# Two-layer transformer trunk: differential and dense attention, gated convolution FFN

A Trainium2 kernel in Tile, and a series of changes to it. Each change is traced through the code, then its result is given.

The kernel runs two layers of attention and feed-forward over 256 rows, held as two row tiles of 128. Each op is recorded in `Plan` with an engine, a cost, read and written keys and a priority; `plan.issue()` then emits every op after all of its recorded dependencies, so priorities choose only among ready ops. A `Buf` stands for a tile of a tagged ring: each of its ops also depends on the recorded users of the tile `bufs` places earlier in that ring. Weights stream from DRAM through `raw`, are split into `whi` and `wlo`, and `mm3` accumulates three matmuls per product in a PSUM bank. ScalarE, VectorE and GpSimd do norms, softmax, convolution and gating, and `finish` adds the last sums to `xs` and stores `out`.

## The inputs

The reference program's inputs, by name, type and shape:

~~~text
x: float32 [1, 256, 1024]
ln_attn_g: float32 [2, 1024]
w_in: float32 [2, 1024, 3072]
qk_norm_g: float32 [2, 4, 64]
diff_lambda: float32 [2, 4, 64]
diff_subln_g: float32 [2, 128]
w_out: float32 [2, 1024, 1024]
ln_ffn_g: float32 [2, 1024]
w_up: float32 [2, 1024, 5632]
conv_w: float32 [2, 3, 5632]
conv_b: float32 [2, 5632]
w_down: float32 [2, 2816, 1024]
rel_bias: float32 [32, 12]
~~~

## The kernel

This version passes the check below.

~~~python
import heapq
import math
from contextlib import ExitStack
import numpy as np
import concourse.bass as bass
import concourse.tile as tile
from concourse import mybir
from concourse._compat import with_exitstack
F32 = mybir.dt.float32
F32R = mybir.dt.float32r
BF16 = mybir.dt.bfloat16
I32 = mybir.dt.int32
AF = mybir.ActivationFunctionType
OP = mybir.AluOpType
AX = mybir.AxisListType
DEPTH = 2
S = 256
D = 1024
KD = D // 128
FF = 2816
NJ = FF // 128
EPS = 1e-6
NEG = -1.0e30
LOWEST = -3.0e38
PART = 1024
RAWS = 5
RING = 7
EBUFS = 3
HIDS = 6
LAG = 2
HOLD = 4
LEAD = 18
HOPS = {("PE", "PE"): 0, ("PE", "Activation"): 197, ("PE", "DVE"): 196, ("Activation", "PE"): 200,
        ("Activation", "Activation"): 150, ("Activation", "DVE"): 150, ("Activation", "Pool"): 61, ("DVE", "PE"): 240,
        ("DVE", "Activation"): 128, ("DVE", "DVE"): 125, ("DVE", "Pool"): 155, ("Pool", "Pool"): 89}
SLACK = 0
HEAT = 6
FILL = 4
FPRI = -0.9
TPRI = 1.5
FIRST = -100
CHUNKS = (1, 0, 4, 3, 2, 5)
GAIN_OF = {0: 0, 1: 1, 3: 2, 4: 3}
URGENT = -1
LOOK = 64
FINE = 4
XPRI = 0.5
ROWPRI = 2.5
PATIENCE = 0.7
OUT_HOLD = 4
ENGINES = ("PE", "Activation", "DVE", "Pool", "SP")
class Buf:
    def __init__(self, plan, pool, tag, shape, dtype, bufs):
        ring = plan.rings.setdefault(tag, [])
        self.before = ring[-bufs] if len(ring) >= bufs else None
        ring.append(self)
        self.make = lambda: pool.tile(shape, dtype, name=tag, tag=tag, bufs=bufs)
        self.tile = None
        self.users = []
    def __call__(self):
        if self.tile is None:
            self.tile = self.make()
        return self.tile
class Plan:
    def __init__(self):
        self.ops = []
        self.rings = {}
        self.writer = {}
        self.readers = {}
        self.tick = 0
    def op(self, eng, cost, fn, r=(), w=(), pri=None, after=(), lat=0):
        i = len(self.ops)
        deps = set(after)
        for k in list(r) + list(w):
            if k in self.writer:
                deps.add(self.writer[k])
            b = k[0]
            if isinstance(b, Buf):
                if b.before is not None:
                    deps.update(b.before.users)
                b.users.append(i)
        for k in w:
            deps.update(self.readers.get(k, ()))
        for k in r:
            self.readers.setdefault(k, []).append(i)
        for k in w:
            self.writer[k] = i
            self.readers[k] = []
        deps.discard(i)
        self.ops.append((eng, cost, fn, deps, self.tick if pri is None else pri, lat))
        return i
    def issue(self):
        n = len(self.ops)
        left = [len(o[3]) for o in self.ops]
        users = [[] for _ in range(n)]
        for i, o in enumerate(self.ops):
            for d in o[3]:
                users[d].append(i)
        ready_at = [0.0] * n
        waiting = {e: [] for e in ENGINES}
        ready = {e: [] for e in ENGINES}
        free = {e: 0.0 for e in ENGINES}
        for i in range(n):
            if not left[i]:
                heapq.heappush(waiting[self.ops[i][0]], (0.0, i))
        issued = 0
        while issued < n:
            best = None
            for e in ENGINES:
                if ready[e]:
                    t = free[e]
                elif waiting[e]:
                    t = max(free[e], waiting[e][0][0])
                else:
                    continue
                if best is None or t < best[0]:
                    best = (t, e)
            t, e = best
            while waiting[e] and waiting[e][0][0] <= t:
                _, i = heapq.heappop(waiting[e])
                heapq.heappush(ready[e], (self.ops[i][4], i))
            p, i = heapq.heappop(ready[e])
            if p > URGENT and waiting[e]:
                soon = [w for w in waiting[e][:LOOK] if self.ops[w[1]][4] <= URGENT]
                if soon and min(soon)[0] < t + PATIENCE * self.ops[i][1]:
                    heapq.heappush(ready[e], (p, i))
                    t, i = min(soon)
                    waiting[e].remove((t, i))
                    heapq.heapify(waiting[e])
            eng, cost, fn, _, _, lat = self.ops[i]
            fn()
            issued += 1
            free[e] = t + cost
            for u in users[i]:
                gap = lat + HOPS.get((e, self.ops[u][0]), 60) + SLACK * (e != self.ops[u][0])
                ready_at[u] = max(ready_at[u], t + cost + gap)
                left[u] -= 1
                if not left[u]:
                    heapq.heappush(waiting[self.ops[u][0]], (ready_at[u], u))
@with_exitstack
def trunk_kernel(ctx: ExitStack, tc: tile.TileContext, x, xt, wi, wo, wu, wd, ln_c, ln_g, qk_g, lam_v, sub_g,
                 cw, cb, tables, maskrow, out):
    nc = tc.nc
    pe, act, dve, pool = nc.tensor, nc.scalar, nc.vector, nc.gpsimd
    consts = ctx.enter_context(tc.tile_pool(name="consts", bufs=1))
    wpool = ctx.enter_context(tc.tile_pool(name="weights", bufs=1))
    work = ctx.enter_context(tc.tile_pool(name="work", bufs=2))
    psum = ctx.enter_context(tc.tile_pool(name="psum", bufs=1, space=bass.MemoryType.PSUM))
    ctx.enter_context(tc.manual_schedule(engines={getattr(mybir.EngineType, e) for e in ENGINES}))
    plan = Plan()
    op = plan.op
    def sb(tag, shape, bufs, dtype=F32, home=None):
        return Buf(plan, home or work, tag, shape, dtype, bufs)
    def bank(tag):
        return Buf(plan, psum, tag, [128, 512], F32, {"acc": 4, "lg": 2, "tp": 2}[tag])
    def c_act(n, accum=0):
        return 70 + 0.83 * n + 93 * accum
    def c_dve(n):
        return 75 + 1.04 * n
    def c_stt(n):
        return 130 + 1.04 * n
    parts = []
    for l in range(DEPTH):
        parts += [("in", l, i) for i in range(24)]
        parts += [("out", l, i) for i in range(8)]
        for j in range(NJ + LAG):
            if j < NJ:
                parts += [("up", l, 2 * j), ("up", l, 2 * j + 1)]
            if j >= LAG:
                parts.append(("down", l, j - LAG))
    src = {"in": wi, "out": wo, "up": wu, "down": wd}
    split = {}
    state = {"part": 0}
    def emit_part():
        m = state["part"]
        kind, l, i = parts[m]
        state["part"] += 1
        raw = sb("raw", [128, PART], RAWS, home=wpool)
        hi = sb("whi", [128, PART], RING, F32R, wpool)
        lo = sb("wlo", [128, PART], RING, F32R, wpool)
        pri = plan.tick - LEAD
        op("SP", 1460, lambda: nc.sync.dma_start(raw(), src[kind][l, i]), w=[(raw, 0)], pri=m, lat=2000)
        steps = 2 if m < FINE else 1
        for z in range(steps):
            o = slice(z * PART // steps, (z + 1) * PART // steps)
            n = PART // steps
            halves = (z,) if steps == 2 else (0, 1)
            op("Activation", c_act(n) + 25, lambda o=o: act.copy(hi()[:, o], raw()[:, o]), r=[(raw, 0)],
               w=[(hi, h) for h in halves], pri=pri)
            op("DVE", c_dve(n), lambda o=o: dve.tensor_sub(lo()[:, o], raw()[:, o], hi()[:, o].bitcast(F32)),
               r=[(raw, 0)] + [(hi, h) for h in halves], w=[(lo, h) for h in halves], pri=pri)
        split[parts[m]] = (hi, lo)
    def weights(kind, l, i):
        while (kind, l, i) not in split:
            emit_part()
        return split[kind, l, i]
    def mm3(out, n, left, right, first, last):
        lh, lhk, ll, llk, rh, rhk, rl, rlk = *left, *right
        cost = 3 + 0.4167 * n
        o = out[0]
        op("PE", cost, lambda: pe.matmul(o(), lh(), rh(), start=first, stop=False), r=lhk + rhk, w=[out[1]])
        op("PE", cost, lambda: pe.matmul(o(), lh(), rl(), start=False, stop=False), r=lhk + rlk, w=[out[1]])
        op("PE", cost, lambda: pe.matmul(o(), ll(), rh(), start=False, stop=last), r=llk + rhk, w=[out[1]])
    xs = consts.tile([128, 2, D], F32, name="xs")
    ident = consts.tile([128, 128], F32, name="ident")
    mhalf = consts.tile([128, 8], F32, name="mhalf")
    bias = consts.tile([128, 12, S], F32, name="bias")
    qkg = consts.tile([128, DEPTH, 4], F32, name="qkg")
    sg = consts.tile([128, DEPTH], F32, name="sg")
    cwt = consts.tile([128, DEPTH, 3, 2, NJ], F32, name="cwt")
    cbt = consts.tile([128, DEPTH, 2, NJ], F32, name="cbt")
    lamv = consts.tile([128, DEPTH], F32, name="lamv")
    gcol = consts.tile([128, KD], F32, name="gcol")
    rl = consts.tile([32, 396], F32, name="rl")
    funcs = {"warm": consts.tile([128, 2], F32, name="warm"), AF.Exp: [], AF.Silu: []}
    def change_table(old, new, pri):
        t = funcs["warm"][:, 0:1]
        funcs[new].append(op("Activation", 1400, lambda: act.activation(t, t, new), after=funcs[old], pri=pri))
        funcs[old].clear()
    def load_x(t):
        h = sb("ln_h", [128, D], 2)
        if t:
            op("SP", 1460, lambda: nc.sync.dma_start(h(), xt[t]), w=[(h, 0), (h, 1)], pri=XPRI, lat=2000)
        else:
            op("SP", 750, lambda: nc.sync.dma_start(gcol, ln_c), w=[("gcol",)], pri=-3, lat=2000)
            for n in range(2):
                c = slice(n * 512, (n + 1) * 512)
                op("SP", 730, lambda c=c: nc.sync.dma_start(h()[:, c], xt[t][:, c]), w=[(h, n)], pri=-2, lat=2000)
            op("SP", 250, lambda: nc.sync.dma_start(rl, tables), w=[("rl",)], pri=-1, lat=2000)
        op("SP", 1460, lambda: nc.sync.dma_start(xs[:, t, :], x[t]), w=[("xs", t, 0), ("xs", t, 1)],
           pri=ROWPRI + t, lat=2000)
        return h
    def first_consts():
        io = consts.tile([128, 128], I32, name="io")
        warm = funcs["warm"]
        heat = consts.tile([128, 256], BF16, name="heat")
        op("Pool", 300, lambda: pool.iota(io, pattern=[[1, 128]], base=0, channel_multiplier=-1), w=[("io",)],
           pri=URGENT)
        def sets():
            dve.memset(heat, 0.0)
            dve.memset(mhalf, -0.5)
            dve.memset(warm, 1.0)
        op("DVE", 300, sets, w=[("sets",), ("mhalf",)], pri=URGENT)
        op("DVE", 135, lambda: dve.tensor_scalar(ident, io, 0.0, None, op0=OP.is_equal), r=[("io",)],
           w=[("ident",)], pri=URGENT)
        op("Activation", 1400, lambda: act.activation(warm[:, 0:1], warm[:, 0:1], AF.Exp), r=[("sets",)], pri=URGENT)
        op("Pool", 464, lambda: pool.tensor_tensor(warm[:, 1:2], warm[:, 1:2], mhalf[:, 0:1], op=OP.pow),
           r=[("sets",)], pri=URGENT)
        hp = bank("lg")
        def warm_up(n):
            for _ in range(n):
                pe.matmul(hp()[:, :256], heat[:, :128], heat, start=True, stop=True)
        op("PE", 213 * 2 * HEAT, lambda: warm_up(2 * HEAT), r=[("sets",)], w=[(hp, 0)], pri=URGENT)
        for _ in range(FILL):
            op("PE", 213, lambda: warm_up(1), r=[("sets",)], w=[(hp, 0)], pri=FPRI)
    def load_gain(i):
        b = sb("lng", [128, D], 1)
        a = ln_g[i]
        op("SP", 1460, lambda: nc.sync.dma_start(b(), bass.AP(tensor=a.tensor, offset=a.offset,
                                                              ap=[[0, 128], [1, D]])), w=[(b, 0)], pri=state["part"] + 8,
           lat=2000)
        return [(b, lambda n=n: b()[:, n * 512:(n + 1) * 512]) for n in range(2)]
    def late_consts():
        lv = sb("sq", [128, 512], 2)
        mr = sb("qn", [128, 512], 2)
        be = sb("sq", [128, 512], 2)
        lam = consts.tile([128, DEPTH, 2], F32, name="lam")
        scr = consts.tile([128, 64], F32, name="lscr")
        def load(dst, a, key):
            op("SP", 300, lambda: nc.sync.dma_start(dst(), a), w=[key], pri=3, lat=2000)
        load(lambda: mr()[:12, :384], maskrow, (mr, 0))
        load(lambda: qkg, qk_g, ("qkg",))
        load(lambda: sg, sub_g, ("sg",))
        load(lambda: cwt, cw, ("cw",))
        load(lambda: cbt, cb, ("cb",))
        load(lambda: lv(), bass.AP(tensor=lam_v.tensor, offset=lam_v.offset, ap=[[0, 128], [1, DEPTH * 256]]), (lv, 0))
        op("DVE", 75, lambda: dve.tensor_scalar(qkg[:, :, 0:3:2], qkg[:, :, 0:3:2], 0.125, None, op0=OP.mult),
           w=[("qkg",)])
        for l in range(DEPTH):
            li = 0.8 - 0.6 * math.exp(-0.3 * l)
            op("DVE", 75, lambda l=l, li=li: dve.tensor_scalar(sg[:, l:l + 1], sg[:, l:l + 1], 1.0 - li, None,
                                                               op0=OP.mult), w=[("sg",)])
            def sums(l=l):
                v = lv().rearrange("p (l m z d) -> p l m z d", l=DEPTH, m=2, z=2)
                for m in range(2):
                    dve.scalar_tensor_tensor(scr, v[:, l, m, 0, :], 1.0, v[:, l, m, 1, :], op0=OP.mult, op1=OP.mult,
                                             accum_out=lam[:, l, m:m + 1])
            def combine(l=l, li=li):
                dve.tensor_sub(lamv[:, l:l + 1], lam[:, l, 0:1], lam[:, l, 1:2])
                dve.tensor_scalar(lamv[:, l:l + 1], lamv[:, l:l + 1], -1.0, -li, op0=OP.mult, op1=OP.add)
            op("DVE", 520, sums, r=[(lv, 0)], w=[("scr",), ("lam", l)])
            op("Activation", 95, lambda l=l: act.activation(lam[:, l, :], lam[:, l, :], AF.Exp), w=[("lam", l)])
            op("DVE", 250, combine, r=[("lam", l)], w=[("lamv", l)])
        bp = bank("lg")
        op("PE", 1300, lambda: pe.matmul(bp()[:12, :384], rl[:, :12], rl[:, 12:], start=True, stop=True),
           r=[("rl",)], w=[(bp, 0)], pri=0.5)
        op("DVE", 470, lambda: dve.tensor_add(be()[:12, :384], bp()[:12, :384], mr()[:12, :384]),
           r=[(bp, 0), (mr, 0)], w=[(be, 0)])
        scratch = nc.dram_tensor("bias_rows", (12, 384), F32, kind="Internal").ap()
        rev = sb("pt0", [128, 12 * S], 1)
        op("SP", 200, lambda: nc.sync.dma_start(scratch, be()[:12, :384]), r=[(be, 0)], w=[("scratch",)], pri=4,
           lat=2200)
        op("SP", 4500, lambda: nc.sync.dma_start(
            rev().rearrange("p (h s) -> p h s", h=12),
            bass.AP(tensor=scratch.tensor, offset=scratch.offset, ap=[[1, 128], [384, 12], [1, S]])),
           r=[("scratch",)], w=[(rev, 0)], pri=4, lat=2200)
        for h in range(12):
            op("Activation", c_act(S), lambda h=h: act.copy(bias[:, h, :], rev()[:, h * S:(h + 1) * S][:, ::-1]),
               r=[(rev, 0)], w=[("bias", h)])
    def new_act():
        return (sb("acth", [128, KD, S], 2, F32R), sb("actl", [128, KD, S], 2, F32R))
    def add_back(t, acc, n, pri):
        o = xs[:, t, n * 512:(n + 1) * 512]
        op("DVE", c_dve(512), lambda: dve.tensor_add(o, acc[n](), o), r=[(acc[n], 0)], w=[("xs", t, n)], pri=pri)
    def layer_norm(t, g, dst, acc=None, defer=False, turned=None):
        h = turned or sb("ln_h", [128, D], 2)
        ss = sb("ln_ss", [128, 2], 2)
        r = sb("ln_r", [128, 2], 4)
        sq = sb("sq", [128, 512], 2) if defer else h
        cols = [slice(n * 512, (n + 1) * 512) for n in range(2)]
        pri = plan.tick if defer else URGENT
        def square(n, after=()):
            o = slice(0, 512) if defer else cols[n]
            op("Activation", c_act(512, 1) + 25, lambda: act.activation(
                sq()[:, o], xs[:, t, cols[n]], AF.Square, scale=D ** -0.5, accum_out=ss()[:, n:n + 1]),
               r=[("xs", t, n)], w=[(sq, 0 if defer else n), (ss, n)], pri=pri, after=after)
        def statistics():
            def go():
                pool.tensor_scalar(r()[:, 1:2], ss()[:, 0:1], ss()[:, 1:2], EPS, op0=OP.add, op1=OP.add)
                pool.tensor_tensor(r()[:, 0:1], r()[:, 1:2], mhalf[:, 0:1], op=OP.pow)
                if defer:
                    pool.tensor_scalar(r()[:, 1:2], r()[:, 1:2], EPS, None, op0=OP.mult)
            op("Pool", 1090 if defer else 820, go, r=[(ss, 0), (ss, 1), ("mhalf",)], w=[(r, 0)], pri=pri)
        def spread(n):
            o = cols[n]
            if g is None:
                pass
            elif defer:
                op("DVE", c_dve(512), lambda: dve.tensor_mul(h()[:, o], xs[:, t, o], g[n][1]()),
                   r=[("xs", t, n), (g[n][0], 0)], w=[(h, n)], pri=URGENT)
            else:
                op("DVE", c_stt(512), lambda: dve.scalar_tensor_tensor(h()[:, o], xs[:, t, o], r()[:, 0:1], g[n][1](),
                                                                       op0=OP.mult, op1=OP.mult),
                   r=[("xs", t, n), (r, 0), (g[n][0], 0)], w=[(h, n)], pri=URGENT)
            hurry = URGENT if g is not None else (FIRST, TPRI)[t]
            if g is None:
                src, have = h, lambda: h()[:, o]
                op("DVE", c_dve(512), lambda: dve.tensor_mul(
                    have().rearrange("p (a b) -> p a b", b=128), have().rearrange("p (a b) -> p a b", b=128),
                    gcol[:, n * 4:n * 4 + 4, None].to_broadcast([128, 4, 128])), r=[("gcol",)], w=[(h, n)], pri=hurry)
            else:
                tp = bank("tp")
                src, have = tp, lambda: tp()
                def turn():
                    for k in range(4):
                        c = (n * 4 + k) * 128
                        pe.transpose(tp()[:, k * 128:(k + 1) * 128], h()[:, c:c + 128], ident)
                op("PE", 435, turn, r=[(h, n), ("ident",)], w=[(tp, 0)], pri=hurry)
            hi = lambda: dst[0]()[:, n * 4:n * 4 + 4, t * 128:(t + 1) * 128]
            lo = lambda: dst[1]()[:, n * 4:n * 4 + 4, t * 128:(t + 1) * 128]
            tv = lambda: have().rearrange("p (a b) -> p a b", b=128)
            sk = (src, n if g is None else 0)
            ks = range(4 * n, 4 * n + 4)
            last = op("Activation", 478, lambda: act.copy(hi(), tv()), r=[sk], w=[(dst[0], k, t) for k in ks],
               pri=hurry)
            op("DVE", c_dve(512), lambda: dve.tensor_sub(lo(), tv(), hi().bitcast(F32)),
               r=[sk] + [(dst[0], k, t) for k in ks], w=[(dst[1], k, t) for k in ks], pri=hurry)
            return last if g is None else None
        for n in range(2):
            if acc is not None:
                add_back(t, acc, n, URGENT)
            if defer:
                last = spread(n)
            else:
                square(n)
        if defer:
            for n in range(2):
                square(n, () if last is None else (last,))
        statistics()
        if not defer:
            for n in range(2):
                spread(n)
        return r
    def attention_layer(l, hT, yT, rms):
        qkT = {c: sb(f"qkT{c}", [128, 4, S], 1) for c in GAIN_OF}
        v = {c: sb(f"v{c}", [128, 2, 512], 1) for c in (2, 5)}
        pt0 = sb("pt0", [128, 12 * S], 1)
        pt1 = sb("pt1", [128, 12, 128], 1)
        sums = {d: sb("sums", [128, 2, 4, 2], 2) for d in (True, False)}
        p0 = lambda: pt0().rearrange("p (h s) -> p h s", h=12)
        def by_head(ap, n, b):
            return ap.rearrange("p (a b) -> p a b", b=b)[:, :n, :]
        def turned(qn):
            tp = bank("tp")
            def turn():
                for a in range(4):
                    pe.transpose(tp()[:, a * 128:(a + 1) * 128], qn()[:, a * 128:(a + 1) * 128], ident)
            op("PE", 435, turn, r=[(qn, 0), ("ident",)], w=[(tp, 0)])
            return tp
        def by_rows(acc, n, width, rows, key):
            qn = sb("qn", [128, 512], 2)
            op("DVE", 602, lambda: dve.tensor_mul(by_head(qn(), n, width), by_head(acc(), n, width),
                                                  rows()[:, :, None].to_broadcast([128, n, width])),
               r=[(acc, 0)] + key, w=[(qn, 0)])
            return qn
        def head_norm(acc, n, width, guard, key):
            sq = sb("sq", [128, 512], 2)
            ss = sb("qk_ss", [128, 8], 2)
            r = sb("qk_r", [128, 8], 2)
            op("Activation", 478, lambda: act.activation(sq(), acc(), AF.Square, scale=width ** -0.5), r=[(acc, 0)],
               w=[(sq, 0)])
            op("DVE", 602, lambda: dve.tensor_reduce(ss()[:, :n], by_head(sq(), n, width), axis=AX.X, op=OP.add),
               r=[(sq, 0)], w=[(ss, 0)])
            def go():
                if guard().shape[-1] == 1:
                    pool.tensor_scalar(ss()[:, :n], ss()[:, :n], guard(), None, op0=OP.add)
                else:
                    pool.tensor_add(ss()[:, :n], ss()[:, :n], guard())
                pool.tensor_tensor(r()[:, :n], ss()[:, :n], mhalf[:, :n], op=OP.pow)
            op("Pool", 670 + 165 * n, go, r=[(ss, 0), ("mhalf",)] + key, w=[(r, 0)])
            return turned(by_rows(acc, n, width, lambda: r()[:, :n], [(r, 0)]))
        def project_qk(c, t, acc):
            tp = head_norm(acc, 8, 64, lambda: rms[t]()[:, 1:2], [(rms[t], 0)])
            op("Activation", 571, lambda: act.activation(qkT[c]()[:, :, t * 128:(t + 1) * 128], by_head(tp(), 4, 128),
                                                         AF.Copy, scale=qkg[:, l, GAIN_OF[c]:GAIN_OF[c] + 1]),
               r=[(tp, 0), ("qkg",)], w=[(qkT[c], t)])
        def softmax(diff, a0, t):
            cq, ck = (0, 1) if diff else (3, 4)
            qT, kT = qkT[cq], qkT[ck]
            n = 128 * (t + 1)
            lg = [bank("lg") for _ in range(2)]
            e = sb("e", [128, 2, 2, S], EBUFS)
            mx = sb("mx", [128, 2, 2], EBUFS)
            su = lambda: sums[diff]()[:, t, a0:a0 + 2, :]
            ks = [(sums[diff], t, a0 + a, s) for a in range(2) for s in range(2)]
            def logits():
                for a in range(2):
                    for s in range(2):
                        p = slice(64 * s, 64 * s + 64)
                        pe.matmul(lg[s]()[:, a * S:a * S + n], qT()[p, a0 + a, t * 128:(t + 1) * 128],
                                  kT()[p, a0 + a, :n], start=True, stop=True)
            op("PE", 4 * 215 * (t + 1), logits, r=[(qT, t)] + [(kT, u) for u in range(t + 1)],
               w=[(lg[0], 0), (lg[1], 0)])
            for a in range(2):
                for s in range(2):
                    h = a0 + a if diff else 4 + 2 * (a0 + a) + s
                    op("DVE", c_dve(n), lambda a=a, s=s, h=h: dve.tensor_tensor_reduce(
                        e()[:, a, s, :n], lg[s]()[:, a * S:a * S + n], bias[:, h, S - n:], 1.0, LOWEST, OP.add, OP.max,
                        mx()[:, a, s:s + 1]), r=[(lg[s], 0), ("bias", h)], w=[(e, a, s), (mx, a, s)])
            op("DVE", 70, lambda: dve.tensor_scalar(mx(), mx(), -1.0, None, op0=OP.mult),
               w=[(mx, a, s) for a in range(2) for s in range(2)])
            for a in range(2):
                for s in range(2):
                    exp = op("Activation", c_act(n) + 210, lambda a=a, s=s: act.activation(
                        e()[:, a, s, :n], e()[:, a, s, :n], AF.Exp, bias=mx()[:, a, s:s + 1], scale=1.0,
                        accum_out=su()[:, a, s:s + 1]), r=[(mx, a, s)], w=[(e, a, s), (sums[diff], t, a0 + a, s)])
                    funcs[AF.Exp].append(exp)
            if diff:
                def weigh():
                    dve.reciprocal(mx()[:, :, 1], su()[:, :, 1])
                    dve.scalar_tensor_tensor(mx()[:, :, 0], su()[:, :, 0], lamv[:, l:l + 1], mx()[:, :, 1],
                                             op0=OP.mult, op1=OP.mult)
                op("DVE", 150, weigh, r=ks + [("lamv", l)], w=[(mx, a, s) for a in range(2) for s in range(2)])
                for a in range(2):
                    op("DVE", c_stt(n), lambda a=a: dve.scalar_tensor_tensor(
                        e()[:, a, 0, :n], e()[:, a, 1, :n], mx()[:, a, 0:1], e()[:, a, 0, :n], op0=OP.mult,
                        op1=OP.add), r=[(mx, a, 0), (e, a, 1)], w=[(e, a, 0)])
            else:
                op("DVE", 75, lambda: dve.reciprocal(mx(), su()), r=ks,
                   w=[(mx, a, s) for a in range(2) for s in range(2)])
                for a in range(2):
                    for s in range(2):
                        op("DVE", 130 + 0.52 * n, lambda a=a, s=s: dve.tensor_scalar(
                            e()[:, a, s, :n], e()[:, a, s, :n], mx()[:, a, s:s + 1], None, op0=OP.mult),
                           r=[(mx, a, s)], w=[(e, a, s)])
            m = 1 if diff else 2
            for a in range(2):
                h = a0 + a if diff else 4 + 2 * (a0 + a)
                tp = bank("tp")
                tv = lambda tp=tp: tp().rearrange("p (b s k) -> p b s k", b=2, s=2)
                def turn(a=a, tv=tv):
                    for b in range(t + 1):
                        for s in range(m):
                            pe.transpose(tv()[:, b, s, :], e()[:, a, s, b * 128:(b + 1) * 128], ident)
                op("PE", 109 * m * (t + 1), turn, r=[(e, a, s) for s in range(m)] + [("ident",)], w=[(tp, 0)])
                op("Activation", c_act(128 * m), lambda h=h, tv=tv: act.copy(
                    p0()[:, h:h + m, t * 128:(t + 1) * 128], tv()[:, 0, :m, :]), r=[(tp, 0)], w=[(pt0, h, t)])
                if t:
                    op("Activation", c_act(128 * m), lambda h=h, tv=tv: act.copy(
                        pt1()[:, h:h + m, :], tv()[:, 1, :m, :]), r=[(tp, 0)], w=[(pt1, h)])
        def diff_out(t):
            ps = bank("lg")
            def go():
                for h in range(4):
                    o = ps()[:, h * 128:(h + 1) * 128]
                    c = slice(h * 128, (h + 1) * 128)
                    pe.matmul(o, p0()[:, h, t * 128:(t + 1) * 128], v[2]()[:, 0, c], start=True, stop=not t)
                    if t:
                        pe.matmul(o, pt1()[:, h, :], v[2]()[:, 1, c], start=False, stop=True)
            op("PE", 4 * 215 * (t + 1), go, r=[(pt0, h, t) for h in range(4)] + [(v[2], u) for u in range(t + 1)]
               + [(pt1, h) for h in range(4) if t], w=[(ps, 0)])
            guard = sb("guard", [128, 4], 2)
            first = lambda: sums[True]()[:, t, :, 0]
            def ends():
                pool.tensor_mul(guard(), first(), first())
                pool.tensor_scalar(guard(), guard(), EPS, None, op0=OP.mult)
            op("Pool", 250, ends, r=[(sums[True], t, h, 0) for h in range(4)], w=[(guard, 0)])
            tp = head_norm(ps, 4, 128, guard, [(guard, 0)])
            hi = lambda: yT[0]()[:, 0:4, t * 128:(t + 1) * 128]
            lo = lambda: yT[1]()[:, 0:4, t * 128:(t + 1) * 128]
            g = sg[:, l:l + 1]
            op("Activation", 571, lambda: act.activation(hi(), by_head(tp(), 4, 128), AF.Copy, scale=g),
               r=[(tp, 0), ("sg",)], w=[(yT[0], 0, t)])
            op("DVE", c_stt(512), lambda: dve.scalar_tensor_tensor(lo(), by_head(tp(), 4, 128), g, hi().bitcast(F32),
                                                                   op0=OP.mult, op1=OP.subtract),
               r=[(tp, 0), ("sg",), (yT[0], 0, t)], w=[(yT[1], 0, t)])
        def moba_out(a):
            ps = bank(("lg", "tp")[a % 2])
            def go():
                for s in range(2):
                    h = 2 * a + s
                    o = ps()[64 * s:64 * s + 64]
                    c = slice(h * 64, (h + 1) * 64)
                    pe.matmul(o[:, 0:S], v[5]()[:, 0, c], p0()[:, 4 + h, :], start=True, stop=False)
                    pe.matmul(o[:, 128:S], v[5]()[:, 1, c], pt1()[:, 4 + h, :], start=False, stop=True)
            h = 4 + 2 * a
            op("PE", 2 * 650, go, r=[(pt0, h, 0), (pt0, h, 1), (pt1, h), (v[5], 0), (v[5], 1)], w=[(ps, 0)])
            hi = lambda: yT[0]()[:, 4 + a, :]
            op("Activation", c_act(S), lambda: act.copy(hi(), ps()[:, :S]), r=[(ps, 0)], w=[(yT[0], 4 + a)])
            op("DVE", c_dve(S), lambda: dve.tensor_sub(yT[1]()[:, 4 + a, :], ps()[:, :S], hi().bitcast(F32)),
               r=[(ps, 0), (yT[0], 4 + a)], w=[(yT[1], 4 + a)])
        def product(acc, i, k, t):
            wh, wl = weights("in", l, 4 * i + k // 2)
            a = (k % 2) * 512
            ts = slice(t * 128, (t + 1) * 128)
            mm3((acc[t], (acc[t], 0)), 512, (lambda: hT[0]()[:, k, ts], [(hT[0], k, t)], lambda: hT[1]()[:, k, ts],
                                             [(hT[1], k, t)]),
                (lambda: wh()[:, a:a + 512], [(wh, k % 2)], lambda: wl()[:, a:a + 512], [(wl, k % 2)]), k == 0,
                k == KD - 1)
            plan.tick += 1
        for i, c in enumerate(CHUNKS):
            acc = [bank("acc") for _ in range(2)]
            if i == 0:
                for t in range(2):
                    for k in range(KD):
                        product(acc, i, k, t)
            else:
                for k in range(0, KD, 2):
                    for t in range(2):
                        product(acc, i, k, t)
                        product(acc, i, k + 1, t)
            for t in range(2):
                if c in GAIN_OF:
                    project_qk(c, t, acc[t])
                else:
                    op("Activation", 571, lambda c=c, t=t, acc=acc: act.activation(
                        v[c]()[:, t, :], acc[t](), AF.Copy, scale=rms[t]()[:, 0:1]),
                       r=[(acc[t], 0), (rms[t], 0)], w=[(v[c], t)])
            if c in (0, 3):
                for a in range(0, 4, 2):
                    for t in range(2):
                        softmax(c == 0, a, t)
            if c == 2:
                for t in range(2):
                    diff_out(t)
            if c == 5:
                for a in range(4):
                    moba_out(a)
    def out_layer(l, yT, norm):
        acc = [[bank("acc") for _ in range(2)] for _ in range(2)]
        def part(t, k):
            wh, wl = weights("out", l, k)
            ts = slice(t * 128, (t + 1) * 128)
            for n in range(2):
                a = n * 512
                key = (0, t) if k < 4 else (k,)
                mm3((acc[t][n], (acc[t][n], 0)), 512, (lambda: yT[0]()[:, k, ts], [(yT[0],) + key],
                                                       lambda: yT[1]()[:, k, ts], [(yT[1],) + key]),
                    (lambda a=a: wh()[:, a:a + 512], [(wh, n)], lambda a=a: wl()[:, a:a + 512], [(wl, n)]), k == 0,
                    k == KD - 1)
                plan.tick += 1
        for k in range(KD - OUT_HOLD):
            for t in range(2):
                part(t, k)
        for t in range(2):
            for k in range(KD - OUT_HOLD, KD):
                part(t, k)
            norm(t, acc[t])
    def ffn_layer(l, hT, last):
        hid = {}
        hids = sb("pt0", [128, 12 * S], 1, F32R)
        pre = {}
        def rows(j, t):
            ps = bank("lg")
            ts = slice(t * 128, (t + 1) * 128)
            for k in range(0, KD, 2):
                wh, wl = weights("up", l, 2 * j + k // 4)
                for kk in (k, k + 1):
                    a = (kk % 4) * 256
                    half = k % 4 // 2
                    mm3((lambda: ps()[:, :S], (ps, 0)), S,
                        (lambda kk=kk: hT[0]()[:, kk, ts], [(hT[0], kk, t)], lambda kk=kk: hT[1]()[:, kk, ts],
                         [(hT[1], kk, t)]),
                        (lambda wh=wh, a=a: wh()[:, a:a + 256], [(wh, half)], lambda wl=wl, a=a: wl()[:, a:a + 256],
                         [(wl, half)]), kk == 0, kk == KD - 1)
                plan.tick += 1
            if t == 0:
                pre[j] = sb("qn", [128, 512], 2)
            p = pre[j]
            op("Activation", c_act(S), lambda: act.copy(p()[:, t * S:(t + 1) * S], ps()[:, :S]), r=[(ps, 0)],
               w=[(p, t)])
        def turn_rows(j):
            ps = [bank("lg"), bank("tp")]
            p = pre[j]
            for z in range(2):
                def go(z=z):
                    for t in range(2):
                        a = t * S + z * 128
                        pe.transpose(ps[z]()[:, t * 128:(t + 1) * 128], p()[:, a:a + 128], ident)
                op("PE", 218, go, r=[(p, 0), (p, 1), ("ident",)], w=[(ps[z], 0)])
            conv(j, ps)
        def cols(j):
            ps = [bank("lg"), bank("tp")]
            if j < NJ - 1:
                order = [(z, k) for h in (0, 4) for z in range(2) for k in (h, h + 2)]
            else:
                order = [(z, k) for z in range(2) for k in range(0, KD, 2)]
            for z, k in order:
                wh, wl = weights("up", l, 2 * j + k // 4)
                for kk in (k, k + 1):
                    a = (kk % 4) * 256 + z * 128
                    half = k % 4 // 2
                    mm3((lambda z=z: ps[z]()[:, :S], (ps[z], 0)), S,
                        (lambda wh=wh, a=a: wh()[:, a:a + 128], [(wh, half)], lambda wl=wl, a=a: wl()[:, a:a + 128],
                         [(wl, half)]),
                        (lambda kk=kk: hT[0]()[:, kk, :], [(hT[0], kk, t) for t in range(2)],
                         lambda kk=kk: hT[1]()[:, kk, :], [(hT[1], kk, t) for t in range(2)]), kk == 0, kk == KD - 1)
                plan.tick += 1
            conv(j, ps)
        def conv(j, ps):
            cv = sb("e", [128, 2, 2, S], EBUFS)
            for z in range(2):
                o = lambda d=0, z=z: cv()[:, 0, z, d:]
                op("Activation", c_act(S) + 160, lambda z=z, o=o: act.activation(
                    o(), ps[z]()[:, :S], AF.Identity, scale=cwt[:, l, 2, z, j:j + 1], bias=cbt[:, l, z, j:j + 1]),
                   r=[(ps[z], 0), ("cw",), ("cb",)], w=[(cv, z)])
                for d in (1, 2):
                    op("DVE", c_stt(S), lambda z=z, d=d, o=o: dve.scalar_tensor_tensor(
                        o(d), ps[z]()[:, :S - d], cwt[:, l, 2 - d, z, j:j + 1], o(d), op0=OP.mult, op1=OP.add),
                       r=[(ps[z], 0), ("cw",)], w=[(cv, z)])
            funcs[AF.Silu].append(op("Activation", c_act(S) + 30, lambda: act.activation(
                cv()[:, 0, 0, :], cv()[:, 0, 0, :], AF.Silu), w=[(cv, 0)]))
            hd = sb("sq", [128, 512], 2)
            at = j % HIDS
            hi = lambda: hids()[:, 2 * at * S:(2 * at + 1) * S]
            lo = lambda: hids()[:, (2 * at + 1) * S:(2 * at + 2) * S]
            op("DVE", c_dve(S), lambda: dve.tensor_mul(hd()[:, :S], cv()[:, 0, 0, :], cv()[:, 0, 1, :]),
               r=[(cv, 0), (cv, 1)], w=[(hd, 0)])
            op("Activation", c_act(S), lambda: act.copy(hi(), hd()[:, :S]), r=[(hd, 0)], w=[(hids, at, 0)])
            op("DVE", c_dve(S), lambda: dve.tensor_sub(lo(), hd()[:, :S], hi().bitcast(F32)), r=[(hd, 0), (hids, at, 0)],
               w=[(hids, at, 1)])
            hid[j] = (hi, lo)
        acc = []
        def down(k, t):
            wh, wl = weights("down", l, k)
            ts = slice(t * 128, (t + 1) * 128)
            hi, lo = hid[k]
            for n in range(2):
                a = n * 512
                at = k % HIDS
                mm3((acc[t][n], (acc[t][n], 0)), 512, (lambda: hi()[:, ts], [(hids, at, 0)], lambda: lo()[:, ts],
                                                       [(hids, at, 1)]),
                    (lambda a=a: wh()[:, a:a + 512], [(wh, n)], lambda a=a: wl()[:, a:a + 512], [(wl, n)]), k == 0,
                    k == NJ - 1)
                plan.tick += 1
        for t in range(2):
            for j in range(2):
                rows(j, t)
        turn_rows(0)
        acc += [[bank("acc") for _ in range(2)] for _ in range(2)]
        for j in range(2, NJ):
            cols(j)
            if j == 2:
                turn_rows(1)
            if j - LAG < NJ - HOLD:
                down(j - LAG, 0)
                down(j - LAG, 1)
        for t in range(2):
            for k in range(NJ - HOLD, NJ):
                down(k, t)
            last(t, acc[t])
    xts = [load_x(0)]
    first_consts()
    h1 = new_act()
    emit_part()
    xts.append(load_x(1))
    rms = [layer_norm(t, None, h1, defer=True, turned=xts[t]) for t in range(2)]
    late_consts()
    for l in range(DEPTH):
        if l:
            change_table(AF.Silu, AF.Exp, plan.tick)
        g2 = load_gain(2 * l + 1)
        yT = new_act()
        attention_layer(l, h1, yT, rms)
        change_table(AF.Exp, AF.Silu, plan.tick)
        h2 = new_act()
        out_layer(l, yT, lambda t, acc: layer_norm(t, g2, h2, acc))
        if l + 1 < DEPTH:
            g1 = load_gain(2 * l + 2)
            h1 = new_act()
            rms = [None, None]
            def again(t, acc):
                rms[t] = layer_norm(t, g1, h1, acc, defer=True)
            ffn_layer(l, h2, again)
        else:
            def finish(t, acc):
                for n in range(2):
                    add_back(t, acc, n, URGENT)
                    o = slice(n * 512, (n + 1) * 512)
                    op("SP", 750, lambda o=o: nc.sync.dma_start(out[t, :, o], xs[:, t, o]), r=[("xs", t, n)],
                       pri=1 << 20, lat=2000)
            ffn_layer(l, h2, finish)
    plan.issue()
def _layout(inp):
    a = {k: np.asarray(v) for k, v in inp.items()}
    c = np.ascontiguousarray
    o = {}
    o["x"] = c(a["x"].reshape(2, 128, D))
    o["xt"] = c(a["x"].reshape(2, 128, KD, 128).transpose(0, 3, 2, 1).reshape(2, 128, D))
    w = a["w_in"].reshape(DEPTH, 4, 2, 128, 6, 512).transpose(0, 4, 1, 3, 2, 5)
    o["wi"] = c(w[:, list(CHUNKS)].reshape(DEPTH, 24, 128, PART))
    o["wo"] = c(a["w_out"].reshape(DEPTH, 8, 128, PART))
    o["wu"] = c(a["w_up"].reshape(DEPTH, 2, 4, 128, 2, NJ, 128).transpose(0, 5, 1, 3, 2, 4, 6)
                .reshape(DEPTH, 2 * NJ, 128, PART))
    o["wd"] = c(a["w_down"].reshape(DEPTH, NJ, 128, PART))
    o["ln_c"] = c(a["ln_attn_g"][0].reshape(KD, 128).T)
    o["ln_g"] = c(np.stack([a["ln_attn_g"], a["ln_ffn_g"]], axis=1).reshape(2 * DEPTH, D))
    o["qk_g"] = c(np.tile(a["qk_norm_g"].transpose(2, 0, 1), (2, 1, 1)))
    o["lam_v"] = c(a["diff_lambda"].reshape(DEPTH * 256))
    o["sub_g"] = c(a["diff_subln_g"].T)
    o["cw"] = c(a["conv_w"].reshape(DEPTH, 3, 2, NJ, 128).transpose(4, 0, 1, 2, 3))
    o["cb"] = c(a["conv_b"].reshape(DEPTH, 2, NJ, 128).transpose(3, 0, 1, 2))
    dist = np.arange(384) - 127
    n = np.maximum(dist, 1)
    large = np.floor(16 + np.log(np.maximum(n, 16) / 16.0) / math.log(64.0) * 16 + 1e-9).astype(np.int64)
    bucket = np.where(dist < 16, np.maximum(dist, 0), np.minimum(large, 31))
    onehot = ((bucket[None, :] == np.arange(32)[:, None]) & (dist >= 0)[None, :]).astype(np.float32)
    o["tables"] = c(np.concatenate([a["rel_bias"], onehot], axis=1))
    o["maskrow"] = np.broadcast_to(np.where(dist >= 0, 0.0, NEG).astype(np.float32), (12, 384)).copy()
    return o
def kernel(**inputs):
    import concourse.bacc as bacc
    from concourse.bass_utils import run_bass_kernel_spmd
    nc = bacc.Bacc("TRN2", target_bir_lowering=False, num_devices=1)
    arrays, args = {}, []
    for name, arr in _layout(inputs).items():
        arrays[f"in_{name}_dram"] = arr
        args.append(nc.dram_tensor(f"in_{name}_dram", arr.shape, mybir.dt.from_np(arr.dtype),
                                   kind="ExternalInput").ap())
    args.append(nc.dram_tensor("out_0_dram", (2, 128, D), F32, kind="ExternalOutput").ap())
    with tile.TileContext(nc) as tc:
        trunk_kernel(tc, *args)
    r = run_bass_kernel_spmd(nc, [arrays], core_ids=[0])
    return r.results[0]["out_0_dram"].reshape(1, S, D)
~~~

## The check

Each version is built for the chip and then run in the instruction-level simulator with its race detector on. The run must end, and the outputs must be finite and agree with the reference within bounds. A version can fail by a data race (a PSUM bank conflict among them), a semaphore race, a deadlock, NaN or inf, wrong values, a read of memory that it has not written, or a refusal by the build. The simulator fills memory that was never written with NaN and refuses most reads of bytes that still belong to an earlier tile. Tile gives a tile its slot at its first write; tiles of one tag take their slots in the order in which the code first writes them, while other ready work may be reordered; a deadlock over slots is found when the kernel is built.

## Change 1, to the kernel above

~~~diff
--- before.py
+++ after.py
@@ -46,6 +46,9 @@
 FINE = 4
 XPRI = 0.5
 ROWPRI = 2.5
+REV = 5.5
+SMALL = 3.2
+GAIN = 8
 PATIENCE = 0.7
 OUT_HOLD = 4
 ENGINES = ("PE", "Activation", "DVE", "Pool", "SP")
@@ -139,7 +142,7 @@
                     heapq.heappush(waiting[self.ops[u][0]], (ready_at[u], u))
 @with_exitstack
 def trunk_kernel(ctx: ExitStack, tc: tile.TileContext, x, xt, wi, wo, wu, wd, ln_c, ln_g, qk_g, lam_v, sub_g,
-                 cw, cb, tables, maskrow, out):
+                 cw, cb, tables, out):
     nc = tc.nc
     pe, act, dve, pool = nc.tensor, nc.scalar, nc.vector, nc.gpsimd
     consts = ctx.enter_context(tc.tile_pool(name="consts", bufs=1))
@@ -211,7 +214,8 @@
     cbt = consts.tile([128, DEPTH, 2, NJ], F32, name="cbt")
     lamv = consts.tile([128, DEPTH], F32, name="lamv")
     gcol = consts.tile([128, KD], F32, name="gcol")
-    rl = consts.tile([32, 396], F32, name="rl")
+    small = sb("lng", [128, D], 1)
+    rl = lambda a, b, n=32: small()[:n, a:b]
     funcs = {"warm": consts.tile([128, 2], F32, name="warm"), AF.Exp: [], AF.Silu: []}
     def change_table(old, new, pri):
         t = funcs["warm"][:, 0:1]
@@ -226,7 +230,7 @@
             for n in range(2):
                 c = slice(n * 512, (n + 1) * 512)
                 op("SP", 730, lambda c=c: nc.sync.dma_start(h()[:, c], xt[t][:, c]), w=[(h, n)], pri=-2, lat=2000)
-            op("SP", 250, lambda: nc.sync.dma_start(rl, tables), w=[("rl",)], pri=-1, lat=2000)
+            op("SP", 250, lambda: nc.sync.dma_start(rl(0, 780), tables), w=[(small, 0)], pri=-1, lat=2000)
         op("SP", 1460, lambda: nc.sync.dma_start(xs[:, t, :], x[t]), w=[("xs", t, 0), ("xs", t, 1)],
            pri=ROWPRI + t, lat=2000)
         return h
@@ -257,18 +261,16 @@
         b = sb("lng", [128, D], 1)
         a = ln_g[i]
         op("SP", 1460, lambda: nc.sync.dma_start(b(), bass.AP(tensor=a.tensor, offset=a.offset,
-                                                              ap=[[0, 128], [1, D]])), w=[(b, 0)], pri=state["part"] + 8,
+                                                              ap=[[0, 128], [1, D]])), w=[(b, 0)], pri=state["part"] + GAIN,
            lat=2000)
         return [(b, lambda n=n: b()[:, n * 512:(n + 1) * 512]) for n in range(2)]
     def late_consts():
         lv = sb("sq", [128, 512], 2)
-        mr = sb("qn", [128, 512], 2)
         be = sb("sq", [128, 512], 2)
         lam = consts.tile([128, DEPTH, 2], F32, name="lam")
         scr = consts.tile([128, 64], F32, name="lscr")
         def load(dst, a, key):
-            op("SP", 300, lambda: nc.sync.dma_start(dst(), a), w=[key], pri=3, lat=2000)
-        load(lambda: mr()[:12, :384], maskrow, (mr, 0))
+            op("SP", 300, lambda: nc.sync.dma_start(dst(), a), w=[key], pri=SMALL, lat=2000)
         load(lambda: qkg, qk_g, ("qkg",))
         load(lambda: sg, sub_g, ("sg",))
         load(lambda: cwt, cw, ("cw",))
@@ -292,18 +294,18 @@
             op("Activation", 95, lambda l=l: act.activation(lam[:, l, :], lam[:, l, :], AF.Exp), w=[("lam", l)])
             op("DVE", 250, combine, r=[("lam", l)], w=[("lamv", l)])
         bp = bank("lg")
-        op("PE", 1300, lambda: pe.matmul(bp()[:12, :384], rl[:, :12], rl[:, 12:], start=True, stop=True),
-           r=[("rl",)], w=[(bp, 0)], pri=0.5)
-        op("DVE", 470, lambda: dve.tensor_add(be()[:12, :384], bp()[:12, :384], mr()[:12, :384]),
-           r=[(bp, 0), (mr, 0)], w=[(be, 0)])
+        op("PE", 1300, lambda: pe.matmul(bp()[:12, :384], rl(0, 12), rl(12, 396), start=True, stop=True),
+           r=[(small, 0)], w=[(bp, 0)], pri=0.5)
+        op("DVE", 470, lambda: dve.tensor_add(be()[:12, :384], bp()[:12, :384], rl(396, 780, 12)),
+           r=[(bp, 0), (small, 0)], w=[(be, 0)], pri=-20)
         scratch = nc.dram_tensor("bias_rows", (12, 384), F32, kind="Internal").ap()
         rev = sb("pt0", [128, 12 * S], 1)
-        op("SP", 200, lambda: nc.sync.dma_start(scratch, be()[:12, :384]), r=[(be, 0)], w=[("scratch",)], pri=4,
+        op("SP", 200, lambda: nc.sync.dma_start(scratch, be()[:12, :384]), r=[(be, 0)], w=[("scratch",)], pri=1.4,
            lat=2200)
         op("SP", 4500, lambda: nc.sync.dma_start(
             rev().rearrange("p (h s) -> p h s", h=12),
             bass.AP(tensor=scratch.tensor, offset=scratch.offset, ap=[[1, 128], [384, 12], [1, S]])),
-           r=[("scratch",)], w=[(rev, 0)], pri=4, lat=2200)
+           r=[("scratch",)], w=[(rev, 0)], pri=REV, lat=2200)
         for h in range(12):
             op("Activation", c_act(S), lambda h=h: act.copy(bias[:, h, :], rev()[:, h * S:(h + 1) * S][:, ::-1]),
                r=[(rev, 0)], w=[("bias", h)])
@@ -745,8 +747,8 @@
     large = np.floor(16 + np.log(np.maximum(n, 16) / 16.0) / math.log(64.0) * 16 + 1e-9).astype(np.int64)
     bucket = np.where(dist < 16, np.maximum(dist, 0), np.minimum(large, 31))
     onehot = ((bucket[None, :] == np.arange(32)[:, None]) & (dist >= 0)[None, :]).astype(np.float32)
-    o["tables"] = c(np.concatenate([a["rel_bias"], onehot], axis=1))
-    o["maskrow"] = np.broadcast_to(np.where(dist >= 0, 0.0, NEG).astype(np.float32), (12, 384)).copy()
+    future = np.broadcast_to(np.where(dist >= 0, 0.0, NEG).astype(np.float32), (32, 384))
+    o["tables"] = c(np.concatenate([a["rel_bias"], onehot, future], axis=1))
     return o
 def kernel(**inputs):
     import concourse.bacc as bacc
~~~

The change appends the mask rows to `tables`, loads them into `small`, a Buf of the one-slot tag `lng`, in place of `rl` and `mr`, and gives several early loads and the bias add new priorities. Two things are to be checked: whether `load_gain` first writes `lng` only after every reader of `small`, and whether `lv` and `be` each get a free `sq` slot in whichever order they are first written.

`small` is the first `Buf` of the ring `lng`, which has one slot. Three ops name `(small, 0)`: the load of `tables`, the matmul into `bp` and the add into `be`. All three are recorded before `for l in range(DEPTH)`, where `load_gain` makes the second `lng` tile with `small` as its `before`. `deps.update(b.before.users)` therefore gives the gain load all three users, and `issue` releases an op only when `left[u]` reaches zero. The columns fit as well: 12 + 384 + 384 = 780 of 1024, and `rl(396, 780, 12)` reads the mask.

In the ring `sq`, with two slots, the deferred `layer_norm` calls make the first two tiles, `lv` is third and `be` fourth. `lv` waits for both squares of `t == 0`, `be` for both squares of `t == 1`. If `be` is written first, only the `t == 0` tile can still be live beside it; if `lv` is first, only the `t == 1` tile can. Later tiles wait on `lv` and `be` in the same alternation, so two slots suffice in either order.

Verdict: it passes the check.

Result: the version passed the check.

## Change 2, on top of change 1

~~~diff
--- before.py
+++ after.py
@@ -214,8 +214,7 @@
     cbt = consts.tile([128, DEPTH, 2, NJ], F32, name="cbt")
     lamv = consts.tile([128, DEPTH], F32, name="lamv")
     gcol = consts.tile([128, KD], F32, name="gcol")
-    small = sb("lng", [128, D], 1)
-    rl = lambda a, b, n=32: small()[:n, a:b]
+    rl = consts.tile([32, 780], F32, name="rl")
     funcs = {"warm": consts.tile([128, 2], F32, name="warm"), AF.Exp: [], AF.Silu: []}
     def change_table(old, new, pri):
         t = funcs["warm"][:, 0:1]
@@ -230,7 +229,7 @@
             for n in range(2):
                 c = slice(n * 512, (n + 1) * 512)
                 op("SP", 730, lambda c=c: nc.sync.dma_start(h()[:, c], xt[t][:, c]), w=[(h, n)], pri=-2, lat=2000)
-            op("SP", 250, lambda: nc.sync.dma_start(rl(0, 780), tables), w=[(small, 0)], pri=-1, lat=2000)
+            op("SP", 250, lambda: nc.sync.dma_start(rl, tables), w=[("rl",)], pri=-1, lat=2000)
         op("SP", 1460, lambda: nc.sync.dma_start(xs[:, t, :], x[t]), w=[("xs", t, 0), ("xs", t, 1)],
            pri=ROWPRI + t, lat=2000)
         return h
@@ -294,10 +293,10 @@
             op("Activation", 95, lambda l=l: act.activation(lam[:, l, :], lam[:, l, :], AF.Exp), w=[("lam", l)])
             op("DVE", 250, combine, r=[("lam", l)], w=[("lamv", l)])
         bp = bank("lg")
-        op("PE", 1300, lambda: pe.matmul(bp()[:12, :384], rl(0, 12), rl(12, 396), start=True, stop=True),
-           r=[(small, 0)], w=[(bp, 0)], pri=0.5)
-        op("DVE", 470, lambda: dve.tensor_add(be()[:12, :384], bp()[:12, :384], rl(396, 780, 12)),
-           r=[(bp, 0), (small, 0)], w=[(be, 0)], pri=-20)
+        op("PE", 1300, lambda: pe.matmul(bp()[:12, :384], rl[:, :12], rl[:, 12:396], start=True, stop=True),
+           r=[("rl",)], w=[(bp, 0)], pri=0.5)
+        op("DVE", 470, lambda: dve.tensor_add(be()[:12, :384], bp()[:12, :384], rl[:12, 396:]),
+           r=[(bp, 0), ("rl",)], w=[(be, 0)], pri=-20)
         scratch = nc.dram_tensor("bias_rows", (12, 384), F32, kind="Internal").ap()
         rev = sb("pt0", [128, 12 * S], 1)
         op("SP", 200, lambda: nc.sync.dma_start(scratch, be()[:12, :384]), r=[(be, 0)], w=[("scratch",)], pri=1.4,
~~~

The change takes the combined table out of the `lng` ring and puts it in a tile of its own, `rl`, of 780 columns in `consts`, tracked under the key `("rl",)`. Two things are to be checked: whether the pools still fit in SBUF with `rl` beside the `lng` slot, and whether the matmul into `bp` and the add into `be` both wait for the load of `rl`.

Tiles are padded to 32 bytes per partition, and a tile of 32 rows takes its bytes on all 128 partitions. `rl` is 780 × 4 = 3,120 bytes, padded to 3,136. The other `consts` tiles take 23,904: `xs` 8,192, `bias` 12,288 and 3,424 in the rest. The weight rings hold 5 + 7 + 7 tiles of 4,096, which is 77,824.

In `work`, `ln_h`, `lng`, the `qkT` and `v` tiles and `e` make twelve slots of 4,096; `acth` and `actl` take 32,768, `pt0` 12,288, `pt1` 6,144, `sq` and `qn` 8,192, and the statistics 608. That is 109,152, with `lng` still there for `load_gain`. The sum is 214,016 bytes. The Trainium skill's page "SBUF — State Buffer" leaves 224 − 16 = 208 KiB, or 212,992 bytes.

The ordering is in place: the load writes `("rl",)`, and both the matmul and the add read it. By this count the pools overrun that limit by at least 1,024 bytes all the same, so `work` cannot be placed and the build stops.

Verdict: the build refuses it.

Result: the version was refused by the build.

~~~text
ValueError: Not enough space for pool "work" with 106.59375 kb per partition, max_allocated=0 in MemoryType.SB. There was 105.4375 kb per partition left
  Pool allocated at kernel.py:150
  line 763, in kernel: trunk_kernel(tc, *args)
~~~

## Change 3, on top of change 1

~~~diff
--- before.py
+++ after.py
@@ -512,7 +512,7 @@
             lo = lambda: yT[1]()[:, 0:4, t * 128:(t + 1) * 128]
             g = sg[:, l:l + 1]
             op("Activation", 571, lambda: act.activation(hi(), by_head(tp(), 4, 128), AF.Copy, scale=g),
-               r=[(tp, 0), ("sg",)], w=[(yT[0], 0, t)])
+               r=[(tp, 0), ("sg",)], w=[(yT[0], 0, t), (yT[0], "rev")])
             op("DVE", c_stt(512), lambda: dve.scalar_tensor_tensor(lo(), by_head(tp(), 4, 128), g, hi().bitcast(F32),
                                                                    op0=OP.mult, op1=OP.subtract),
                r=[(tp, 0), ("sg",), (yT[0], 0, t)], w=[(yT[1], 0, t)])
@@ -542,15 +542,10 @@
             plan.tick += 1
         for i, c in enumerate(CHUNKS):
             acc = [bank("acc") for _ in range(2)]
-            if i == 0:
+            for k in range(0, KD, 2):
                 for t in range(2):
-                    for k in range(KD):
-                        product(acc, i, k, t)
-            else:
-                for k in range(0, KD, 2):
-                    for t in range(2):
-                        product(acc, i, k, t)
-                        product(acc, i, k + 1, t)
+                    product(acc, i, k, t)
+                    product(acc, i, k + 1, t)
             for t in range(2):
                 if c in GAIN_OF:
                     project_qk(c, t, acc[t])
~~~

The change gives the first chunk the same alternating order over `t` as the other chunks, and adds a second written key, `(yT[0], "rev")`, to the activation in `diff_out`. Two things are to be checked: whether each `acc[t]` bank still receives its products from `k == 0` to `k == KD - 1` in order, and whether the added key leaves the plan's dependencies acyclic and every reader of `yT[0]` ordered.

`KD` is 8, so `k` takes 0, 2, 4 and 6, and for each `t` the body calls `product` with `k` and `k + 1`. Bank `acc[t]` thus receives 0 to 7 in order, 24 matmuls chained through the key `(acc[t], 0)`, with `k == 0` starting and `k == KD - 1` stopping the group. The two open groups lie in different `Buf`s of 512 fp32 columns, one PSUM bank each; the Trainium skill's page "PSUM — Partial Sum Buffer" says that a starting matmul clears bits in its own bank only. Each `in` weight part has all 12 matmuls recorded before the part seven later reuses its slot.

`(yT[0], "rev")` is written by the activation for `t == 0` and the one for `t == 1`, and read by no op. It adds one edge per layer, from the first to the second. `op` collects only ops recorded earlier and discards `i`, so every edge points backwards and no circle can form. The activation still writes `(yT[0], 0, t)`, the key that the subtract and `out_layer` read for `k < 4`; `moba_out` writes `(yT[0], 4 + a)` for the others.

Verdict: it passes the check.

Result: the version passed the check.
